# A change to a kernel

A Trainium2 kernel in raw Bass for eight cores. Each change is traced through the code before it is run; then its result is given, and at the end why.

## The inputs

From the reference program:

~~~python
D_MODEL = 1024
BATCH = 1
SEQ = 1024
DEPTH = 1
CHUNK = 64
LEFT_CHUNKS = 8
BAND = (LEFT_CHUNKS + 1) * CHUNK
REL_CLIP = 128
REL_TABLE = CHUNK + REL_CLIP
RWKV_HEAD_DIM = 64
RWKV_WIDTH = D_MODEL
RWKV_HEADS = RWKV_WIDTH // RWKV_HEAD_DIM
DECAY_LORA = 64
ICLR_LORA = 64
GATE_LORA = 160
RWKV_IN = 3 * RWKV_WIDTH + DECAY_LORA + ICLR_LORA + GATE_LORA
ATT_HEAD_DIM = 64
ATT_WIDTH = D_MODEL
ATT_HEADS = ATT_WIDTH // ATT_HEAD_DIM
IN_WIDTH = RWKV_IN + 3 * ATT_WIDTH + 2 * D_MODEL
MEM_TOKENS = 256
MEM_HEADS = 4
MEM_WIDTH = D_MODEL // 2
MEM_HEAD_DIM = MEM_WIDTH // MEM_HEADS
FFN_HIDDEN = ((8 * D_MODEL) // 3 + 255) // 256 * 256
NORM_EPS = 1e-6
GROUP_NORM_EPS = 64e-5
MASK_VALUE = -1e30
kernel_name = "hybrid_rwkv7_chunkattn_gated_block"
_drawn_inputs = setup_inputs
def setup_inputs(seed: int = 0) -> dict:
    key = jax.random.key(seed)
    ks = iter(jax.random.split(key, 48))
    def nrm(shape, scale):
        return jax.random.normal(next(ks), shape, jnp.float32) * scale
    def gain(width=D_MODEL):
        return 1.0 + nrm((DEPTH, width), 0.02)
    L = DEPTH
    return {
        "x": nrm((BATCH, SEQ, D_MODEL), 1.0),
        "mem": nrm((BATCH, MEM_TOKENS, D_MODEL), 1.0),
        "g_pre_mix": gain(),
        "g_post_mix": gain(),
        "w_in": nrm((L, D_MODEL, IN_WIDTH), D_MODEL ** -0.5),
        "shift_mix": jax.random.uniform(next(ks), (L, RWKV_IN), jnp.float32),
        "decay_base": jax.random.uniform(next(ks), (L, RWKV_WIDTH), jnp.float32, -6.0, -1.0),
        "decay_up": nrm((L, DECAY_LORA, RWKV_WIDTH), DECAY_LORA ** -0.5),
        "iclr_base": nrm((L, RWKV_WIDTH), 0.5),
        "iclr_up": nrm((L, ICLR_LORA, RWKV_WIDTH), ICLR_LORA ** -0.5),
        "gate_up": nrm((L, GATE_LORA, RWKV_WIDTH), GATE_LORA ** -0.5),
        "key_norm_scale": 0.85 + nrm((L, RWKV_WIDTH), 0.02),
        "key_iclr_scale": 1.0 + nrm((L, RWKV_WIDTH), 0.02),
        "bonus_scale": nrm((L, RWKV_HEADS, RWKV_HEAD_DIM), 0.1),
        "lnx_w": gain(RWKV_WIDTH),
        "lnx_b": nrm((L, RWKV_WIDTH), 0.02),
        "rel_bias": nrm((L, ATT_HEADS, REL_TABLE), 0.1),
        "w_branch_a": nrm((L, RWKV_WIDTH, D_MODEL), RWKV_WIDTH ** -0.5),
        "w_branch_b": nrm((L, ATT_WIDTH, D_MODEL), ATT_WIDTH ** -0.5),
        "w_out": nrm((L, D_MODEL, D_MODEL), D_MODEL ** -0.5),
        "g_pre_cross": gain(),
        "g_post_cross": gain(),
        "g_mem": gain(),
        "w_q_mem": nrm((L, D_MODEL, MEM_WIDTH), D_MODEL ** -0.5),
        "w_kv_mem": nrm((L, D_MODEL, 2 * MEM_WIDTH), D_MODEL ** -0.5),
        "w_o_mem": nrm((L, MEM_WIDTH, D_MODEL), MEM_WIDTH ** -0.5),
        "g_pre_ffn": gain(),
        "g_post_ffn": gain(),
        "w_ffn_in": nrm((L, D_MODEL, 2 * FFN_HIDDEN), D_MODEL ** -0.5),
        "w_ffn_out": nrm((L, FFN_HIDDEN, D_MODEL), FFN_HIDDEN ** -0.5),
    }
def setup_inputs(seed=0):
    import zlib
    import numpy as np
    out = dict(_drawn_inputs(seed))
    spreads = {}
    factors = {'g_post_mix': 3.771,
     'key_norm_scale': 3.572,
     'key_iclr_scale': 3.351,
     'lnx_w': 3.913,
     'lnx_b': 3.724,
     'rel_bias': 5.006,
     'g_pre_cross': 4.537,
     'g_post_cross': 12.656,
     'g_mem': 2.949,
     'g_pre_ffn': 3.923,
     'g_post_ffn': 26.455}
    for name, (base, spread) in spreads.items():
        noise = np.random.default_rng([zlib.crc32(name.encode()), seed]).standard_normal(out[name].shape)
        drawn = base * np.exp(spread * noise) if base else spread * noise
        out[name] = __import__('jax').numpy.asarray(drawn.astype(out[name].dtype))
    for name, factor in factors.items():
        out[name] = (out[name] * factor).astype(out[name].dtype)
    return out
~~~

## The kernel

This version passes the check below. Parts that the changes do not touch are left out, as marked.

~~~python
from contextlib import ExitStack
import numpy as np
import concourse.bass as bass
from concourse import mybir
F32 = mybir.dt.float32
F32R = mybir.dt.float32r
ALU = mybir.AluOpType
ACT = mybir.ActivationFunctionType
AX = mybir.AxisListType
P = 128
CORES = 8
D = 1024
SEQ = 1024
KT = D // P
NT = SEQ // P
HALF = 512
PAIRS = D // P
C = 64
NC = SEQ // C
OWN = SEQ - P
N = 64
# ... lines 22 to 25 left out
BAND = BANDT * P
# ... lines 27 to 30 left out
MEM = 256
MH = 4
FFN = 2816
FFT = FFN // P
FN = 352
EXP_HALF = 0.6065306597126334
EPS = 1e-6
GN_EPS = 64e-5
# ... lines 39 to 52 left out
Q_PRE = PAIRS * PP
# ... lines 54 to 59 left out
BLOCK_ORDER = [(name, i) for i in range(PAIRS) for name in PAIR_BLOCKS]
# ... lines 61 to 66 left out
RAWS, SPLITS = 2, 2
SQRT_SET, SIGMOID_SET, EXP_SET, SILU_SET = "sqrt_and_others", "sigmoid_and_others", "natural_log_exp_and_others", "silu_and_others"
# ... lines 69 to 89 left out
PLACES = {f"seq{n}": ["0"] for n in range(1, 15)}
# ... lines 91 to 107 left out
    scan, after = 1 <= i <= PAIRS, i >= 2
# ... lines 109 to 132 left out
    def sb(self, name, shape, dt=F32, ctx=None):
        return (ctx or self.ctx).enter_context(self.nc.sbuf_tensor(name, shape, dt))
    def sem(self, *names):
        found = [self.ctx.enter_context(self.nc.semaphore(n)) for n in names]
        return found if len(found) > 1 else found[0]
# ... lines 138 to 143 left out
        e.ident = e.consts[:, C_ID:C_ID + P]
# ... lines 145 to 148 left out
        e.sgate = e.sb("sig_gate", [P, 2, P])
        e.yb = e.sb("att_out", [P, PAIRS, P])
        e.sg = e.sb("gates", [P, 2, D])
        e.mem_k, e.mem_v = (e.sb(n, [P, SEQ]) for n in ("mem_k", "mem_v"))
        e.psum = ctx.enter_context(nc.psum_tensor("banks", [P, 8 * HALF], F32))
        e.ps = [e.psum[:, b * HALF:(b + 1) * HALF] for b in range(8)]
# ... lines 155 to 174 left out
        junk = e.sb("squares", [P, D], ctx=ctx)
        st = e.sb("stats", [P, 2, NT], ctx=ctx)
        ext = e.sb("ext", [2 * PAIRS, EXT], ctx=ctx)
        x_in = [e.sem(f"x_in{i}") for i in range(NT)]
        par_in, rel_in, squared, ms_made, sd_made, rs_made, x_normed, transposed, hi_made, lo_made, ext_made = e.sem(
            "par_in", "rel_in", "squared", "ms_made", "sd_made", "rs_made", "x_normed", "transposed", "hi_made", "lo_made", "ext_made")
        bank = lambda kt: e.ps[kt % 8]
        cols = lambda g: slice(g * HALF, (g + 1) * HALF)
# ... lines 183 to 268 left out
    done = sum(n for at, n in LEVELS_AT.items() if at < slot)
    return range(done, done + LEVELS_AT.get(slot, 0))
def mix_phase(e, mix):
    nc, d = e.nc, e.d
    sb = lambda name, shape, dt=F32: e.sb(name, shape, dt, mix)
# ... lines 274 to 296 left out
    st = sb("state", [P, 2, N])
    kT, vT, mask = (sb(n, [P, BAND]) for n in ("att_k", "att_v", "att_mask"))
    pr, bias = (sb(n, [P, 2, BAND]) for n in ("probs", "bias"))
    Bm = pr[:].rearrange("p j c -> p (j c)")[:, 0:SEQ].rearrange("p (t m) -> p t m", m=P)
    wide = lambda t: (t if isinstance(t, bass.AP) else t[:]).rearrange("p n k -> p (n k)")
    pT = [wide(T)[:, 0:BAND], wide(FA)[:, 0:BAND]]
    vtm = sb("att_v_tok", [P, BANDT, P])
    qT = sb("att_q", [P, P])
    top, less_top, sums, parts = (sb(n, [P, 2]) for n in ("att_max", "att_less_max", "att_sums", "att_parts"))
# ... lines 306 to 310 left out
    each = lambda ap, n: ap.rearrange("p (c t) -> p c t", t=1).broadcast_to([P, ap.shape[1], n])
# ... lines 312 to 345 left out
        for place in PLACES[name]:
            eng.wait_ge(filled[place], counts[place, name, i])
    def taken_out(eng, name, i):
        for place in PLACES[name]:
            eng.wait_ge(emptied[place], counts[place, name, i])
    def product_done(eng, name, i):
        place = PLACES[name][-1]
# ... lines 353 to 418 left out
        tt = nc.gpsimd.tensor_tensor
# ... lines 420 to 476 left out
    def _(pe):
        mm, tr = nc.tensor.matmul, nc.tensor.transpose
# ... lines 479 to 496 left out
        def step(name, i):
# ... lines 498 to 593 left out
            elif name in ("TV", "TB", "TQ", "TK"):
                src = {"TB": bt, "TK": kt_, "TQ": kq, "TV": vz}[name]
# ... lines 596 to 707 left out
    def _(act):
        go = nc.scalar.activation
# ... lines 710 to 726 left out
        def last_pair(name, i):
            part = int(name[-1]) if name[-1].isdigit() else 0
# ... lines 729 to 746 left out
        def scan(name, i):
            place = PLACES[name][0]
            filled_with(act, name, i)
            if name == "A":
                for q in range(BLK):
                    part = slice(q * B32, (q + 1) * B32)
# ... lines 753 to 769 left out
        def next_pair(name, i):
# ... lines 771 to 784 left out
            elif name in ("up0", "up1"):
                part = int(name[2])
# ... lines 787 to 847 left out
        def memory(name, i):
            part = int(name[-1]) if name[-1].isdigit() else 0
# ... lines 850 to 913 left out
    def _(vec):
        tt, ts, stt = nc.vector.tensor_tensor, nc.vector.tensor_scalar, nc.vector.scalar_tensor_tensor
        def shift(dst, mix_, name, i):
            src = two_of(name)
# ... lines 918 to 931 left out
        def last_pair(name, i):
            if name == "sc":
                vec.wait_ge(bias_masked, i)
                filled_with(vec, name, i)
                for j, place in ((0, U_), (1, "0")):
                    b = BANKS_OF[place][0]
                    nc.vector.tensor_tensor_reduce(out=pr[:, j], in0=e.psum[:, b * HALF:b * HALF + BAND], in1=bias[:, j], scale=1.0, scalar=-3e38, op0=ALU.add, op1=ALU.max,
                                                   accum_out=top[:, j:j + 1]).then_inc(emptied[place], 1)
# ... lines 940 to 968 left out
        def memory(name, i):
            part = int(name[-1]) if name[-1].isdigit() else 0
# ... lines 971 to 985 left out
        def levels(i, slot):
# ... lines 987 to 989 left out
            for s in cleared_at(slot):
                below, pairs = B32 - 1 - s, s // 2 + 1
                W = W_lane[:, 0:below * pairs].rearrange("p (i c) -> p i c", c=pairs)
                row = T_lane[:, s:s + 1, 0:pairs].broadcast_to([P, below, pairs])
# ... lines 994 to 997 left out
        def scan(name, i):
# ... lines 999 to 1007 left out
            elif name == "B":
                filled_with(vec, name, i)
                tt(Bs[:], by_chunk(two_of(name)), many(const(C_LOW, C), NB), ALU.mult).then_inc(emptied[T_], 1)
            elif name == "own":
                filled_with(vec, name, i)
                upto = const(C_UPEQ, C).rearrange("p (j a t) -> p j a t", j=1, a=1).broadcast_to([P, 2, 2, C])
                src = two_of(name).rearrange("p (j a t) -> p j a t", j=2, t=C)[:, :, 0:2]
                tt(own[:], src, upto, ALU.mult).then_inc(emptied[X_], 1)
# ... lines 1016 to 1026 left out
            elif name == "X32":
                filled_with(vec, name, i)
                ts(X32[:], by_chunk(two_of(name))[:, :, 0:B32], -1.0, None, ALU.mult).then_inc(emptied[T_], 1)
            elif name == "KE":
                filled_with(vec, name, i)
                taken_out(vec, "TK", i)
                tt(by_head(Km), by_head(Km), two_of(name).rearrange("p (j c k) -> p j c k", j=2, k=N), ALU.subtract).then_inc(emptied[X_], 1)
            elif name == "ownK":
                filled_with(vec, name, i)
                tt(Kr[:], own[:, :, 1], by_bank(two_of(name))[:, :, 0:C], ALU.subtract).then_inc(emptied[U_], 1)
            elif name == "ownQ":
                filled_with(vec, name, i)
                tt(Gr[:], by_bank(rt[:, (i - 1) % 2]), by_bank(two_of(name))[:, :, 0:C], ALU.subtract).then_inc(emptied[T_], 1)
            elif name == "QE":
                filled_with(vec, name, i)
                tt(GT[:].rearrange("p h c k -> p (h c) k"), many(const(C_EYE, N), NB), by_chunk(two_of(name)), ALU.subtract).then_inc(emptied[U_], 1)
            elif name == "H":
                filled_with(vec, name, i)
                scale = lam[:, (i - 1) % 3].rearrange("p (c h k) -> p h c k", h=2, k=1).broadcast_to([P, 2, NT, N])
                tt(H[:], two_of(name).rearrange("p (h c k) -> p h c k", h=2, k=N), scale, ALU.mult).then_inc(emptied[X_], 1)
        ts(om[:], e.par[:], -1.0, 1.0, ALU.mult, ALU.add).then_inc(om_made, 1)
# ... lines 1048 to 1076 left out
                if 1 <= i <= PAIRS:
                    levels(i, slot)
                for name in states[1:]:
                    state(name, i)
UNITS = [("wa", 8), ("wo", 8), ("cq", 4), ("co", 4)]
# ... lines 1082 to 1091 stand in the diff
    after = {}
    for k, u in enumerate(SPLIT_UNITS):
        if k >= SPLIT_RING:
            used = max([SPLIT_UNITS[k - SPLIT_RING]] + [w for w in WHOLE_UNITS if w <= u - RING])
            after.setdefault(used, []).append(k)
    return after
# ... lines 1098 to 1105 stand in the diff
        sb = lambda name, shape, dt=F32: e.sb(f"tail_{name}", shape, dt, ctx)
        ring = sb("w_ring", [P, RING, 2 * HALF])
# ... lines 1108 to 1137 stand in the diff
        width_of = lambda u: 2 * (FN if FFN_UNITS[0] <= u < FFN_UNITS[1] else HALF)
        def low_made(eng, k):
            eng.wait_ge(w_lo, k + 1)
        @block.sync
        def _(sp):
            def unit(u):
                if u >= RING:
                    if u - RING in WHOLE_UNITS:
                        sp.wait_ge(u_done, u - RING + 1)
                    else:
                        low_made(sp, SPLIT_UNITS.index(u - RING))
                f0, f1 = FFN_UNITS
                if f0 <= u < f1:
                    sp.dma_start(ring[:, u % RING, 0:2 * FN], d["ffn_units"][u - f0]).then_inc(u_in[u % RING], 16)
                else:
# ... lines 1153 to 1161 stand in the diff
            def unit(u, banks, lhs, width, kts, first, last_kt):
                to = e.ps[banks][:, 0:width]
                if u in WHOLE_UNITS:
                    pe.wait_ge(u_in[u % RING], 16 * (u // RING + 1))
                    for n, kt in enumerate(kts):
                        last = mm(to, lhs(kt), ring[:, u % RING, n * width:(n + 1) * width], start=kt == first, stop=kt == last_kt)
                else:
                    k = SPLIT_UNITS.index(u)
                    low_made(pe, k)
                    for n, kt in enumerate(kts):
                        hi, lo = lhs(kt)
                        w_high, w_low = (w[:, k % SPLIT_RING, n * width:(n + 1) * width] for w in (whi, wlo))
                        mm(to, hi, w_high, start=kt == first, stop=False)
# ... lines 1175 to 1186 stand in the diff
                        pe.wait_ge(ready, before + steps * (k // 4 + 1))
# ... lines 1188 to 1230 stand in the diff
                    pe.wait_ge(hidT_lo, n - 1)
                for k, t in enumerate(new_tiles(n)):
                    last = tr(e.ps[4 + n % 2][:, k * P:(k + 1) * P], hid[:, t * P:(t + 1) * P], e.ident)
                last.then_inc(hidT_mm, 1)
            for n in range(FFN // FN):
                if n >= 2:
                    pe.wait_ge(hid_made, n - 1)
# ... lines 1238 to 1252 stand in the diff
            def load_rows(rows, done):
                for n in rows:
                    act.dma_start(rowg[:, n % ROW_PLACES], bass.AP(tensor=d["g_rows"].tensor, offset=n * D, ap=[[0, P], [1, D]])).then_inc(done, 16)
            def split(k):
                u = SPLIT_UNITS[k]
                act.wait_ge(u_in[u % RING], 16 * (u // RING + 1))
# ... lines 1259 to 1343 stand in the diff
            def split(k):
                u = SPLIT_UNITS[k]
# ... lines 1346 to 1378 stand in the diff
            ts(gst[:, 0], gst[:, 0], -1.0 / N, None, ALU.mult).then_inc(gn, 1)
            gn_done("mean")
            tt(heads(y[:]), heads(y[:]), each(gst[:, 0], N), ALU.add).then_inc(gn, 1)
            gn_done("center")
# ... lines 1383 to 1442 stand in the diff
                vec.wait_ge(hidT_copied, n + 1)
# ... lines 1444 to 1466 stand in the diff
def units_of(w, width=HALF):
# ... lines 1468 to 1473 stand in the diff
    c[:, C_ID:C_ID + P] = r == t
    c[:, C_LOW:C_LOW + C] = t[:, :C] < r % C
    c[:, C_UPEQ:C_UPEQ + C] = r % C <= t[:, :C]
    c[:, C_EYE:C_EYE + N] = r % N == np.arange(N)[None, :]
# ... lines 1478 to 1481 left out
def inverse_start():
    row, pair = np.arange(B32)[:, None], np.arange(B32 // 2)[None, :]
    lanes = [row == 2 * pair + lane % B32 // NB for lane in range(P)]
    return np.stack(lanes).reshape(P, B32 * B32 // 2).astype(np.float32)
def attention_mask(core):
    row, col = np.arange(P)[:, None], np.arange(BAND)[None, :]
    seen = (col >= row // CH * CH) & (col < LEFT + (row // CH + 1) * CH) & (core * P + P - BAND + col >= 0)
    return np.where(seen, 0.0, MASKED).astype(np.float32)
def lay_out(i):
    a = {k: v[0] for k, v in i.items()}
    win = a["w_in"]
    cols = lambda s, n: win[:, s:s + n]
    base = 3 * D + 288
    r, k, v = (blocks_of(cols(n * D, D)) for n in range(3))
    aq, ak, av = (blocks_of(cols(base + n * D, D)) for n in range(3))
    lora = np.zeros((D, LORA_BLOCKS * P), win.dtype)
    lora[:, 0:288] = cols(3 * D, 288)
    by_name = {"k": k, "r": r, "v": v, "ak": ak, "av": av, "aq": aq}
# ... lines 1500 to 1506 stand in the diff
    gate_up[0], gate_up[1, :32] = a["gate_up"][:P], a["gate_up"][P:]
    lora_up = np.concatenate([a["decay_up"], a["iclr_up"]]).reshape(P, PAIRS, P).transpose(1, 0, 2)
    sm = a["shift_mix"]
    rows = np.stack([sm[0:D], sm[D:2 * D], sm[2 * D:3 * D], a["decay_base"], a["iclr_base"], a["key_norm_scale"], a["key_iclr_scale"], a["bonus_scale"].reshape(-1)])
# ... lines 1511 to 1538 left out
~~~

## The check

Each version is built for the chip and then run in the instruction-level simulator with its race detector on. The run must end, and the outputs must be finite and agree with the reference within bounds. A version can fail by a data race, a semaphore race, a deadlock, NaN or inf, wrong values, a read of memory that it has not written, or a refusal by the build. The simulator fills memory that was never written with NaN and refuses most reads of bytes that still belong to an earlier tile.

## Change 1, to the kernel above

~~~diff
--- before.py
+++ after.py
@@ -1082,10 +1082,11 @@
 UNITS += [(f"f{n}{s}", 4) for n in range(FFN // FN) for s in "gu"] + [("fd", FFT)]
 FIRST = {name: sum(k for _, k in UNITS[:n]) for n, (name, _) in enumerate(UNITS)}
 LAST = {name: FIRST[name] + k for name, k in UNITS}
+MIDDLE = {name: FIRST[name] + k // 2 for name, k in UNITS}
 N_UNITS = sum(k for _, k in UNITS)
 FFN_UNITS = (FIRST["f0g"], FIRST["fd"])
 RING, SPLIT_RING = 9, 4
-WHOLE = ("co",)
+WHOLE = ("cq", "co")
 SPLIT_UNITS = [u for name, k in UNITS if name not in WHOLE for u in range(FIRST[name], FIRST[name] + k)]
 WHOLE_UNITS = [u for name, k in UNITS if name in WHOLE for u in range(FIRST[name], FIRST[name] + k)]
 def splits_after():
@@ -1098,8 +1099,9 @@
 SPLITS_AFTER = splits_after()
 (ROW_LNW, ROW_LNB, ROW_POST_MIX, ROW_PRE_CROSS, ROW_POST_CROSS, ROW_PRE_FFN, ROW_POST_FFN) = range(7)
 GAIN_ROWS, ROW_PLACES = 7, 5
-NORM_ROWS = [n % ROW_PLACES for n in (ROW_POST_MIX, ROW_PRE_CROSS, ROW_POST_CROSS, ROW_PRE_FFN, ROW_POST_FFN)]
-GN_STEPS = ["sum", "mean", "center", "square", "var", "ms", "rs", "scale", "gain", "add"]
+GN_STEPS = ["sum", "mean", "center", "square", "var", "scale", "gain", "add"]
+(NORM_POST_MIX, NORM_PRE_CROSS, NORM_POST_CROSS, NORM_PRE_FFN, NORM_POST_FFN) = range(5)
+EARLY_DOWN = 4
 def tail_phase(e):
     nc, d = e.nc, e.d
     with ExitStack() as ctx:
@@ -1108,30 +1110,38 @@
         whi, wlo = (sb(n, [P, SPLIT_RING, 2 * HALF], F32R) for n in ("w_high", "w_low"))
         rowg = sb("gain_rows", [P, ROW_PLACES, D])
         x, tmp, mixed = (sb(n, [P, D]) for n in ("x_own", "scaled_rows", "merged"))
-        junk = tmp
+        both_gains, x_gained = sb("both_gains", [P, D]), sb("x_gained", [P, D])
         sg = e.sg
-        ahi, alo = (sb(n, [P, 2, KT, P], F32R) for n in ("act_high", "act_low"))
+        ahi, alo = (sb(n, [P, KT, P], F32R) for n in ("act_high", "act_low"))
+        hT = sb("cross_in_T", [P, KT, P])
         km, vm = e.mem_k[:].rearrange("p (h t) -> p h t", h=MH), e.mem_v[:].rearrange("p (t n) -> p t n", t=2)
-        q, qT, oT = sb("cross_q", [P, MH * P]), sb("cross_q_T", [P, MH, P]), sb("cross_out", [P, MH, P])
-        pr, pT = sb("cross_probs", [P, MH, MEM]), sb("cross_probs_T", [P, MH * 2, P])
+        qT, oT = sb("cross_q_T", [P, MH, P]), sb("cross_out", [P, MH, P])
+        pr, pT = sb("cross_probs", [P, MH, MEM]), sb("cross_probs_T", [P, MH, 2 * P])
         hid = sb("ffn_hidden", [P, FFN])
         gup = hid[:, 0:2 * D].rearrange("p (t d) -> p t d", t=2)
         hid_hi, hid_lo = (sb(n, [P, FFT, P], F32R) for n in ("ffn_hidden_high", "ffn_hidden_low"))
-        st, gst, sm = sb("stats", [P, 16]), sb("group_stats", [P, 4, 2 * PAIRS]), sb("cross_small", [P, 4, MH])
+        st, gst, sm = sb("norm_stats", [P, 5, 5]), sb("group_stats", [P, 4, 2 * PAIRS]), sb("cross_small", [P, 4, MH])
+        eps = sb("eps", [P, 2])
         u_in = [e.sem(f"u_in{s}") for s in range(RING)]
         w_hi, w_lo, bonus_made, y_gated, scaled_b = e.sem("u_high", "u_low", "bonus_made", "y_gated", "scaled_b")
         yT_lo, mT_lo, hT_lo, hidT_lo = e.sem("yT_low", "mT_low", "hT_low", "hidT_low")
         u_done, rows_in, rows_in2, rows_in3, gup_in, x_in, out_done = e.sem("u_done", "rows_in", "rows2_in", "rows3_in", "gup_in", "x_own_in", "out_done")
-        n_sq, n_ms, n_root, n_rs, n_scaled, x_made, xn_made = e.sem("n_sq", "n_ms", "n_root", "n_rs", "n_scaled", "residual_made", "xn_made")
-        gn, gn_root, gate_mm = e.sem("gn", "gn_root", "gate_mm")
+        eps_set, n_sq, x_made, hx_made, gains_made = e.sem("eps_set", "n_sq", "residual_made", "hx_made", "gains_made")
+        gained_rows, gained_u, out_made, final_gained = e.sem("gained_rows", "gained_u", "out_made", "final_gained")
+        gn, gn_ln, gn_root, gate_mm = e.sem("gn", "gn_ln", "gn_root", "gate_mm")
         yT_mm, yT_copied, merged, mT_mm, mT_copied, hT_mm, hT_copied = e.sem("yT_mm", "yT_copied", "merges", "mT_mm", "mT_copied", "hT_mm", "hT_copied")
-        q_copied, qT_mm, qT_copied, s_mm, s_max, s_exp, s_norm, pT_mm, pT_copied, o_mm, o_copied = e.sem(
-            "q_copied", "qT_mm", "qT_copied", "s_mm", "s_max", "s_exp", "s_norm", "pT_mm", "pT_copied", "o_mm", "o_copied")
+        cT_mm, cT_copied, q_mm, qT_copied, s_mm, s_max, s_exp, s_norm, pT_mm, pT_copied, o_mm, o_copied, s_sums = e.sem(
+            "cT_mm", "cT_copied", "q_mm", "qT_copied", "s_mm", "s_max", "s_exp", "s_norm", "pT_mm", "pT_copied", "o_mm", "o_copied", "s_sums")
         silu, hid_made, hidT_mm, hidT_copied = e.sem("silu_made", "hid_made", "hidT_mm", "hidT_copied")
         span = lambda b, n: e.psum[:, b * HALF:b * HALF + n]
         wide = lambda t: (t if isinstance(t, bass.AP) else t[:]).rearrange("p k t -> p (k t)")
         heads = lambda ap: ap.rearrange("p (h n) -> p h n", n=N)
         each = lambda ap, n: ap.rearrange("p (c t) -> p c t", t=1).broadcast_to([P, ap.shape[1], n])
+        half = lambda h: slice(h * HALF, (h + 1) * HALF)
+        gain_row = lambda n: rowg[:, n % ROW_PLACES]
+        s_bank, q_bank, pT_bank = (6, 7, 3, 2), (4, 5, 4, 5), (0, 1, 4, 5)
+        stat = lambda n, what: st[:, n, what:what + 1]
+        (SUM0, SUM1, BIAS, LOG, RS) = range(5)
         tiles_after = [(n + 1) * FN // P for n in range(FFN // FN)]
         new_tiles = lambda n: range(tiles_after[n - 1] if n else 0, tiles_after[n])
         block = ctx.enter_context(nc.Block())
@@ -1153,9 +1163,10 @@
                     sp.dma_start(ring[:, u % RING], d["units"][u if u < f0 else u - (f1 - f0)]).then_inc(u_in[u % RING], 16)
             for u in range(N_UNITS):
                 unit(u)
-            sp.wait_ge(x_made, 3)
-            sp.dma_start(e.out, x[:]).then_inc(out_done, 16)
-            sp.wait_ge(out_done, 16)
+            for h in range(2):
+                sp.wait_ge(out_made, h + 1)
+                sp.dma_start(e.out[:, half(h)], x[:, half(h)]).then_inc(out_done, 16)
+            sp.wait_ge(out_done, 32)
         @block.tensor
         def _(pe):
             mm, tr = nc.tensor.matmul, nc.tensor.transpose
@@ -1175,12 +1186,14 @@
                         mm(to, lo, w_high, start=False, stop=False)
                         last = mm(to, hi, w_low, start=False, stop=kt == last_kt)
                 last.then_inc(u_done, 1)
+            def gemm_unit(name, n, bank, lhs, kts):
+                side, k = divmod(n, kts // 2)
+                unit(FIRST[name] + n, bank + side, lhs, HALF, (2 * k, 2 * k + 1), 0, kts - 1)
             def gemm(name, bank, lhs, kts, ready=None, before=0):
-                for n in range(LAST[name] - FIRST[name]):
-                    k = n // 2
-                    if ready and n % 4 == 0:
-                        pe.wait_ge(ready, before + n // 4 + 1)
-                    unit(FIRST[name] + n, bank + n % 2, lhs, HALF, (2 * k, 2 * k + 1), 0, kts - 1)
+                for n in range(kts):
+                    if ready and n < kts // 2 and n % 2 == 0:
+                        pe.wait_ge(ready, before + n // 2 + 1)
+                    gemm_unit(name, n, bank, lhs, kts)
             def transposed(src, ready, before, done, steps=1):
                 for k in range(KT):
                     if k % 4 == 0:
@@ -1188,43 +1201,62 @@
                     last = tr(span(0, D)[:, k * P:(k + 1) * P], src[:, k * P:(k + 1) * P], e.ident)
                     if k % 4 == 3:
                         last.then_inc(done, 1)
-            place = lambda n: lambda kt: (ahi[:, n, kt], alo[:, n, kt])
+            place = lambda kt: (ahi[:, kt], alo[:, kt])
             pe.wait_ge(gup_in, 16)
             for h in range(2):
-                cols = slice(h * HALF, (h + 1) * HALF)
-                mm(e.ps[h], e.sgate[:, 0], gup[:, 0, cols], start=True, stop=False)
-                last = mm(e.ps[h], e.sgate[0:32, 1], gup[0:32, 1, cols], start=False, stop=True)
+                mm(e.ps[h], e.sgate[:, 0], gup[:, 0, half(h)], start=True, stop=False)
+                last = mm(e.ps[h], e.sgate[0:32, 1], gup[0:32, 1, half(h)], start=False, stop=True)
             last.then_inc(gate_mm, 1)
             transposed(e.y_tok, y_gated, 0, yT_mm)
-            gemm("wa", 2, place(0), KT, yT_lo)
+            gemm("wa", 2, place, KT, yT_lo)
             transposed(mixed, merged, 0, mT_mm, 2)
-            gemm("wo", 2, place(0), KT, mT_lo)
-            transposed(tmp, xn_made, 0, hT_mm)
-            for n in range(4):
-                if n % 2 == 0:
-                    pe.wait_ge(hT_lo, n // 2 + 1)
-                unit(FIRST["cq"] + n, 4, place(1), HALF, (2 * n, 2 * n + 1), 0, KT - 1)
-            pe.wait_ge(q_copied, 1)
+            gemm("wo", 2, place, KT, mT_lo)
+            transposed(tmp, hx_made, 0, cT_mm)
+            def queries(h):
+                if h >= 2:
+                    pe.wait_ge(qT_copied, h - 1)
+                for kt in range(KT):
+                    u = FIRST["cq"] + kt // 2
+                    if h == 0 and kt % 2 == 0:
+                        pe.wait_ge(u_in[u % RING], 16 * (u // RING + 1))
+                    if h == 0 and kt % 4 == 0:
+                        pe.wait_ge(cT_copied, kt // 4 + 1)
+                    last = mm(e.ps[q_bank[h]][:, 0:P], ring[:, u % RING, kt % 2 * HALF + h * P:kt % 2 * HALF + (h + 1) * P], hT[:, kt], start=kt == 0, stop=kt == KT - 1)
+                    if h == MH - 1 and kt % 2 == 1:
+                        last.then_inc(u_done, 1)
+                if h < MH - 1:
+                    last.then_inc(q_mm, 1)
+            def scores(h):
+                pe.wait_ge(qT_copied, h + 1)
+                if h == 2:
+                    pe.wait_ge(x_made, 1)
+                mm(e.ps[s_bank[h]][:, 0:MEM], qT[:, h], km[:, h], start=True, stop=True).then_inc(s_mm, 1)
+            def probs_T(h):
+                pe.wait_ge(s_norm, h + 1)
+                for t in range(2):
+                    last = tr(e.ps[pT_bank[h]][:, t * P:(t + 1) * P], pr[:, h, t * P:(t + 1) * P], e.ident)
+                last.then_inc(pT_mm, 1)
+            def attended(h):
+                pe.wait_ge(pT_copied, h + 1)
+                for t in range(2):
+                    last = mm(e.ps[6 + h // 2][:, h % 2 * P:(h % 2 + 1) * P], vm[:, t, h * P:(h + 1) * P], pT[:, h, t * P:(t + 1) * P], start=t == 0, stop=t == 1, skip_group_check=True)
+                last.then_inc(o_mm, 1)
+            queries(0)
+            queries(1)
             for h in range(MH):
-                last = tr(e.ps[5][:, h * P:(h + 1) * P], q[:, h * P:(h + 1) * P], e.ident)
-            last.then_inc(qT_mm, 1)
-            pe.wait_ge(qT_copied, 1)
+                scores(h)
+                if h + 2 < MH:
+                    queries(h + 2)
+            probs_T(0)
+            probs_T(1)
             for h in range(MH):
-                last = mm(span(6, 2 * HALF)[:, h * MEM:(h + 1) * MEM], qT[:, h], km[:, h], start=True, stop=True, skip_group_check=True)
-            last.then_inc(s_mm, 1)
-            pe.wait_ge(s_norm, 2)
-            for h in range(MH):
-                for t in range(2):
-                    last = tr(span(0, 2 * HALF)[:, (2 * h + t) * P:(2 * h + t + 1) * P], pr[:, h, t * P:(t + 1) * P], e.ident)
-            last.then_inc(pT_mm, 1)
-            pe.wait_ge(pT_copied, 1)
-            for h in range(MH):
-                for t in range(2):
-                    last = mm(e.ps[2][:, h * P:(h + 1) * P], vm[:, t, h * P:(h + 1) * P], pT[:, 2 * h + t], start=t == 0, stop=t == 1, skip_group_check=True)
-            last.then_inc(o_mm, 1)
-            pe.wait_ge(o_copied, 1)
-            gemm("co", 4, lambda kt: oT[:, kt], MH)
-            transposed(tmp, xn_made, 2, hT_mm)
+                attended(h)
+                if h + 2 < MH:
+                    probs_T(h + 2)
+            for n in range(MH):
+                pe.wait_ge(o_copied, 1 + n % 2)
+                gemm_unit("co", n, 4, lambda kt: oT[:, kt], MH)
+            transposed(tmp, hx_made, 2, hT_mm)
             def hidden_T(n):
                 pe.wait_ge(hid_made, n + 1)
                 if n >= 2:
@@ -1238,15 +1270,16 @@
                 for s, b in (("g", n % 2 * 2), ("u", n % 2 * 2 + 1)):
                     for k in range(4):
                         if n == 0 and s == "g" and k % 2 == 0:
-                            pe.wait_ge(hT_lo, 3 + k // 2)
-                        unit(FIRST[f"f{n}{s}"] + k, b, place(0), FN, (2 * k, 2 * k + 1), 0, KT - 1)
+                            pe.wait_ge(hT_lo, 1 + k // 2)
+                        unit(FIRST[f"f{n}{s}"] + k, b, place, FN, (2 * k, 2 * k + 1), 0, KT - 1)
                 if n:
                     hidden_T(n - 1)
-            hidden_T(FFN // FN - 1)
             for n in range(FFT):
-                k = n // 2
-                pe.wait_ge(hidT_lo, min(m for m in range(FFN // FN) if tiles_after[m] >= 2 * k + 2) + 1)
-                unit(FIRST["fd"] + n, 6 + n % 2, lambda kt: (hid_hi[:, kt], hid_lo[:, kt]), HALF, (2 * k, 2 * k + 1), 0, FFT - 1)
+                if n == EARLY_DOWN:
+                    hidden_T(FFN // FN - 1)
+                if n < FFT // 2:
+                    pe.wait_ge(hidT_lo, min(m for m in range(FFN // FN) if tiles_after[m] >= 2 * n + 2) + 1)
+                gemm_unit("fd", n, 6, lambda kt: (hid_hi[:, kt], hid_lo[:, kt]), FFT)
         @block.scalar
         def _(act):
             go = nc.scalar.activation
@@ -1259,85 +1292,84 @@
                 if k >= SPLIT_RING:
                     act.wait_ge(u_done, SPLIT_UNITS[k - SPLIT_RING] + 1)
                 go(whi[:, k % SPLIT_RING, 0:width_of(u)], ring[:, u % RING, 0:width_of(u)], ACT.Copy).then_inc(w_hi, 1)
-            def used(name):
-                for u in range(FIRST[name], LAST[name]):
+            def used(name, units=None):
+                for u in range(FIRST[name], LAST[name]) if units is None else [FIRST[name] + n for n in units]:
                     for k in SPLITS_AFTER.get(u, ()):
                         split(k)
-            def high_of(n, src, ready, before, done):
+            def high_of(src, ready, before, done):
                 for h in range(2):
-                    cols = slice(h * HALF, (h + 1) * HALF)
                     act.wait_ge(ready, before + h + 1)
-                    go(wide(ahi[:, n])[:, cols], src[:, cols], ACT.Copy).then_inc(done, 1)
-            def root(n):
-                act.wait_ge(n_ms, n + 1)
-                go(st[:, 5 + n:6 + n], st[:, n:n + 1], ACT.Sqrt).then_inc(n_root, 1)
-            def squares_of(n, src):
-                if n:
-                    act.wait_ge(n_sq, n)
-                go(junk[:], src, ACT.Square, accum_out=st[:, n:n + 1]).then_inc(n_sq, 1)
+                    go(wide(ahi)[:, half(h)], src[:, half(h)], ACT.Copy).then_inc(done, 1)
+            def factor(n, sums, bias):
+                act.wait_ge(n_sq, 4 * n + 2)
+                go(stat(n, LOG), sums, ACT.Ln, scale=1.0 / D, bias=bias).then_inc(n_sq, 1)
+                act.wait_ge(n_sq, 4 * n + 3)
+                go(stat(n, RS), stat(n, LOG), ACT.Exp, scale=-0.5).then_inc(n_sq, 1)
+            def factor_of_product(n, name, bank):
+                act.wait_ge(u_done, MIDDLE[name])
+                go(mixed[:, half(0)], span(bank, HALF), ACT.Square, accum_out=stat(n, SUM0)).then_inc(n_sq, 1)
+                act.wait_ge(n_sq, 4 * n + 1)
+                go(stat(n, BIAS), stat(n, SUM0), ACT.Identity, scale=1.0 / D, bias=eps[:, 0:1])
+                act.wait_ge(u_done, LAST[name])
+                go(mixed[:, half(1)], span(bank + 1, HALF), ACT.Square, accum_out=stat(n, SUM1)).then_inc(n_sq, 1)
+                factor(n, stat(n, SUM1), stat(n, BIAS))
+            def factor_of_residual(n):
+                act.wait_ge(x_made, n // 2 + 1)
+                go(mixed[:], x[:], ACT.Square, accum_out=stat(n, SUM1)).then_inc(n_sq, 2)
+                factor(n, stat(n, SUM1), eps[:, 0:1])
             act.dma_start(gup[:], d["gate_up2"]).then_inc(gup_in, 16)
             load_rows((ROW_LNB, ROW_LNW), rows_in)
-            nc.scalar.preload_act_table_set(SQRT_SET)
-            act.wait_ge(gn, GN_STEPS.index("ms") + 1)
-            go(gst[:, 2], gst[:, 1], ACT.Sqrt).then_inc(gn_root, 1)
+            nc.scalar.preload_act_table_set(EXP_SET)
+            act.wait_ge(eps_set, 2)
+            act.wait_ge(gn, GN_STEPS.index("var") + 1)
+            go(gst[:, 2], gst[:, 1], ACT.Ln, scale=1.0 / N, bias=eps[:, 1:2]).then_inc(gn_ln, 1)
+            act.wait_ge(gn_ln, 1)
+            go(gst[:, 3], gst[:, 2], ACT.Exp, scale=-0.5).then_inc(gn_root, 1)
             for k in range(SPLIT_RING):
                 split(k)
             act.dma_start(x[:], d["x_win"][OWN:, :]).then_inc(x_in, 16)
             load_rows((ROW_POST_MIX, ROW_PRE_CROSS, ROW_POST_CROSS), rows_in2)
-            high_of(0, span(0, D), yT_mm, 0, yT_copied)
+            high_of(span(0, D), yT_mm, 0, yT_copied)
             used("wa")
             act.wait_ge(y_gated, 2)
             load_rows(range(ROW_PLACES, GAIN_ROWS), rows_in3)
             act.wait_ge(u_done, LAST["wa"])
-            high_of(0, span(0, D), mT_mm, 0, mT_copied)
+            high_of(span(0, D), mT_mm, 0, mT_copied)
             used("wo")
-            act.wait_ge(u_done, LAST["wo"])
-            squares_of(0, span(2, D))
-            root(0)
-            act.wait_ge(x_made, 1)
-            squares_of(1, x[:])
-            root(1)
-            high_of(1, span(0, D), hT_mm, 0, hT_copied)
-            nc.scalar.preload_act_table_set(EXP_SET)
+            act.wait_ge(mT_mm, 2)
+            factor_of_product(NORM_POST_MIX, "wo", 2)
+            act.wait_ge(cT_mm, 1)
+            go(wide(hT)[:, half(0)], span(0, HALF), ACT.Copy).then_inc(cT_copied, 1)
+            factor_of_residual(NORM_PRE_CROSS)
+            for h in range(MH):
+                act.wait_ge(s_max, 2 * h + 2)
+                go(pr[:, h], e.ps[s_bank[h]][:, 0:MEM], ACT.Exp, scale=stat(NORM_PRE_CROSS, RS), bias=sm[:, 1, h:h + 1], accum_out=sm[:, 2, h:h + 1]).then_inc(s_exp, 1)
+            for h in range(MH):
+                act.wait_ge(pT_mm, h + 1)
+                go(pT[:, h], e.ps[pT_bank[h]][:, 0:2 * P], ACT.Copy).then_inc(pT_copied, 1)
             used("cq")
-            act.wait_ge(u_done, LAST["cq"])
-            go(q[:], e.ps[4], ACT.Copy, scale=float(P) ** -0.5).then_inc(q_copied, 1)
-            act.wait_ge(qT_mm, 1)
-            go(wide(qT), e.ps[5], ACT.Copy).then_inc(qT_copied, 1)
-            act.wait_ge(s_max, 2)
-            for h in range(MH):
-                go(pr[:, h], span(6, D)[:, h * MEM:(h + 1) * MEM], ACT.Exp, bias=sm[:, 1, h:h + 1], accum_out=sm[:, 2, h:h + 1]).then_inc(s_exp, 1)
-            act.wait_ge(pT_mm, 1)
-            go(wide(pT), span(0, D), ACT.Copy).then_inc(pT_copied, 1)
-            act.wait_ge(o_mm, 1)
-            go(wide(oT), e.ps[2], ACT.Copy).then_inc(o_copied, 1)
-            nc.scalar.preload_act_table_set(SQRT_SET)
+            factor_of_product(NORM_POST_CROSS, "co", 4)
+            high_of(span(0, D), hT_mm, 0, hT_copied)
             used("co")
-            act.wait_ge(u_done, LAST["co"])
-            squares_of(2, span(4, D))
-            root(2)
-            act.wait_ge(x_made, 2)
-            squares_of(3, x[:])
-            root(3)
+            used("f0g", (0,))
+            factor_of_residual(NORM_PRE_FFN)
             nc.scalar.preload_act_table_set(SILU_SET)
-            high_of(0, span(0, D), hT_mm, 2, hT_copied)
             def hidden_T(n):
                 of = new_tiles(n)
                 act.wait_ge(hidT_mm, n + 1)
                 go(hid_hi[:, of[0]:of[-1] + 1].rearrange("p k t -> p (k t)"), span(4 + n % 2, len(of) * P), ACT.Copy).then_inc(hidT_copied, 1)
             for n in range(FFN // FN):
-                used(f"f{n}g")
+                used(f"f{n}g", None if n else range(1, 4))
                 act.wait_ge(u_done, LAST[f"f{n}g"])
-                go(hid[:, n * FN:(n + 1) * FN], span(n % 2 * 2, FN), ACT.Silu).then_inc(silu, 1)
+                go(hid[:, n * FN:(n + 1) * FN], span(n % 2 * 2, FN), ACT.Silu, scale=stat(NORM_PRE_FFN, RS)).then_inc(silu, 1)
                 used(f"f{n}u")
                 if n:
                     hidden_T(n - 1)
+            nc.scalar.preload_act_table_set(EXP_SET)
+            used("fd", range(EARLY_DOWN - 2))
             hidden_T(FFN // FN - 1)
-            nc.scalar.preload_act_table_set(SQRT_SET)
-            used("fd")
-            act.wait_ge(u_done, LAST["fd"])
-            squares_of(4, span(6, D))
-            root(4)
+            used("fd", range(EARLY_DOWN - 2, FFT))
+            factor_of_product(NORM_POST_FFN, "fd", 6)
         @block.vector
         def _(vec):
             tt, ts, stt = nc.vector.tensor_tensor, nc.vector.tensor_scalar, nc.vector.scalar_tensor_tensor
@@ -1346,33 +1378,32 @@
                 part = slice(0, width_of(u))
                 vec.wait_ge(w_hi, k + 1)
                 tt(wlo[:, k % SPLIT_RING, part], ring[:, u % RING, part], whi[:, k % SPLIT_RING, part].bitcast(F32), ALU.subtract).then_inc(w_lo, 1)
-            def used(name, n=None):
-                for u in range(FIRST[name], LAST[name]) if n is None else [FIRST[name] + n]:
+            def used(name, units=None):
+                for u in range(FIRST[name], LAST[name]) if units is None else [FIRST[name] + n for n in units]:
                     for k in SPLITS_AFTER.get(u, ()):
                         split(k)
-            def low_of(n, src, high, before, done):
+            def low_of(src, high, before, done):
                 for h in range(2):
-                    cols = slice(h * HALF, (h + 1) * HALF)
                     vec.wait_ge(high, before + h + 1)
-                    tt(wide(alo[:, n])[:, cols], src[:, cols], wide(ahi[:, n])[:, cols].bitcast(F32), ALU.subtract).then_inc(done, 1)
-            def norm_scale(n):
-                vec.wait_ge(n_sq, n + 1)
-                ts(st[:, n:n + 1], st[:, n:n + 1], 1.0 / D, EPS, ALU.mult, ALU.add).then_inc(n_ms, 1)
-                vec.wait_ge(n_root, n + 1)
-                nc.vector.reciprocal(st[:, n:n + 1], st[:, 5 + n:6 + n]).then_inc(n_rs, 1)
-                vec.wait_ge(n_rs, n + 1)
-            def add_normed(n, src):
-                norm_scale(n)
-                stt(out=tmp[:], in0=src, scalar=st[:, n:n + 1], in1=rowg[:, NORM_ROWS[n]], op0=ALU.mult, op1=ALU.mult).then_inc(n_scaled, 1)
-                vec.wait_ge(n_scaled, n // 2 + 1)
-                tt(x[:], x[:], tmp[:], ALU.add).then_inc(x_made, 1)
-            def normed(n):
-                norm_scale(n)
+                    tt(wide(alo)[:, half(h)], src[:, half(h)], wide(ahi)[:, half(h)].bitcast(F32), ALU.subtract).then_inc(done, 1)
+            def next_input(n, name, bank):
                 for h in range(2):
-                    cols = slice(h * HALF, (h + 1) * HALF)
-                    stt(out=tmp[:, cols], in0=x[:, cols], scalar=st[:, n:n + 1], in1=rowg[:, NORM_ROWS[n], cols], op0=ALU.mult, op1=ALU.mult).then_inc(xn_made, 1)
+                    vec.wait_ge(u_done, (MIDDLE, LAST)[h][name])
+                    if h == 0:
+                        vec.wait_ge(gains_made, n + 2)
+                    tt(tmp[:, half(h)], span(bank + h, HALF), both_gains[:, half(h)], ALU.mult).then_inc(gained_rows, 1)
+                vec.wait_ge(n_sq, 4 * n + 4)
+                for h in range(2):
+                    vec.wait_ge(gained_rows, n + h + 1)
+                    stt(out=tmp[:, half(h)], in0=tmp[:, half(h)], scalar=stat(n, RS), in1=x_gained[:, half(h)], op0=ALU.mult, op1=ALU.add).then_inc(hx_made, 1)
+            def residual(n, bank, row):
+                tt(mixed[:], span(bank, D), gain_row(row), ALU.mult).then_inc(gained_u, 1)
+                vec.wait_ge(gained_u, n // 2 + 1)
+                stt(out=x[:], in0=mixed[:], scalar=stat(n, RS), in1=x[:], op0=ALU.mult, op1=ALU.add).then_inc(x_made, 1)
             def gn_done(name):
                 vec.wait_ge(gn, GN_STEPS.index(name) + 1)
+            nc.vector.memset(eps[:, 0:1], EPS).then_inc(eps_set, 1)
+            nc.vector.memset(eps[:, 1:2], GN_EPS).then_inc(eps_set, 1)
             y = e.y_tok
             nc.vector.reduce_sum(gst[:, 0], heads(y[:]), AX.X).then_inc(gn, 1)
             gn_done("sum")
@@ -1383,60 +1414,73 @@
             tt(tmp[:], y[:], y[:], ALU.mult).then_inc(gn, 1)
             gn_done("square")
             nc.vector.reduce_sum(gst[:, 1], heads(tmp[:]), AX.X).then_inc(gn, 1)
-            gn_done("var")
-            ts(gst[:, 1], gst[:, 1], 1.0 / N, GN_EPS, ALU.mult, ALU.add).then_inc(gn, 1)
             vec.wait_ge(gn_root, 1)
-            nc.vector.reciprocal(gst[:, 3], gst[:, 2]).then_inc(gn, 1)
-            gn_done("rs")
             tt(heads(y[:]), heads(y[:]), each(gst[:, 3], N), ALU.mult).then_inc(gn, 1)
             vec.wait_ge(rows_in, 16 * 2)
             gn_done("scale")
-            tt(y[:], y[:], rowg[:, ROW_LNW], ALU.mult).then_inc(gn, 1)
+            tt(y[:], y[:], gain_row(ROW_LNW), ALU.mult).then_inc(gn, 1)
             vec.wait_ge(bonus_made, 2)
             gn_done("gain")
             tt(y[:], y[:], mixed[:], ALU.add).then_inc(gn, 1)
             vec.wait_ge(gate_mm, 1)
-            vec.wait_ge(gn, len(GN_STEPS))
+            gn_done("add")
             for h in range(2):
-                cols = slice(h * HALF, (h + 1) * HALF)
-                tt(y[:, cols], span(h, HALF), y[:, cols], ALU.mult).then_inc(y_gated, 1)
+                tt(y[:, half(h)], span(h, HALF), y[:, half(h)], ALU.mult).then_inc(y_gated, 1)
             for k in range(SPLIT_RING):
                 split(k)
-            low_of(0, span(0, D), yT_copied, 0, yT_lo)
+            low_of(span(0, D), yT_copied, 0, yT_lo)
             for h in range(2):
-                cols = slice(h * HALF, (h + 1) * HALF)
-                tt(sg[:, 1, cols], span(4 + h, HALF), sg[:, 1, cols], ALU.mult).then_inc(scaled_b, 1)
+                tt(sg[:, 1, half(h)], span(4 + h, HALF), sg[:, 1, half(h)], ALU.mult).then_inc(scaled_b, 1)
             used("wa")
-            vec.wait_ge(u_done, LAST["wa"])
-            vec.wait_ge(scaled_b, 2)
             for h in range(2):
-                cols = slice(h * HALF, (h + 1) * HALF)
-                tt(mixed[:, cols], span(2 + h, HALF), sg[:, 0, cols], ALU.mult).then_inc(merged, 1)
+                vec.wait_ge(u_done, (MIDDLE, LAST)[h]["wa"])
+                vec.wait_ge(scaled_b, h + 1)
+                tt(mixed[:, half(h)], span(2 + h, HALF), sg[:, 0, half(h)], ALU.mult).then_inc(merged, 1)
                 vec.wait_ge(merged, 2 * h + 1)
-                tt(mixed[:, cols], mixed[:, cols], sg[:, 1, cols], ALU.add).then_inc(merged, 1)
-            low_of(0, span(0, D), mT_copied, 0, mT_lo)
+                tt(mixed[:, half(h)], mixed[:, half(h)], sg[:, 1, half(h)], ALU.add).then_inc(merged, 1)
+            low_of(span(0, D), mT_copied, 0, mT_lo)
             used("wo")
-            vec.wait_ge(x_in, 16)
-            vec.wait_ge(rows_in2, 16 * 3)
-            add_normed(0, span(2, D))
-            vec.wait_ge(x_made, 1)
-            normed(1)
-            low_of(1, span(0, D), hT_copied, 0, hT_lo)
+            next_input(NORM_POST_MIX, "wo", 2)
+            vec.wait_ge(cT_mm, 2)
+            nc.vector.tensor_copy(wide(hT)[:, half(1)], span(1, HALF)).then_inc(cT_copied, 1)
+            residual(NORM_POST_MIX, 2, ROW_POST_MIX)
+            def query(h):
+                if h < MH - 1:
+                    vec.wait_ge(q_mm, h + 1)
+                else:
+                    vec.wait_ge(u_done, LAST["cq"])
+                ts(qT[:, h], e.ps[q_bank[h]][:, 0:P], float(P) ** -0.5, None, ALU.mult).then_inc(qT_copied, 1)
+            def largest(h):
+                vec.wait_ge(s_mm, h + 1)
+                nc.vector.reduce_max(sm[:, 0, h:h + 1], e.ps[s_bank[h]][:, 0:MEM], AX.X).then_inc(s_max, 1)
+                vec.wait_ge(s_max, 2 * h + 1)
+                vec.wait_ge(n_sq, 4 * NORM_PRE_CROSS + 4)
+                ts(sm[:, 1, h:h + 1], sm[:, 0, h:h + 1], stat(NORM_PRE_CROSS, RS), -1.0, ALU.mult, ALU.mult).then_inc(s_max, 1)
+            def probabilities(h):
+                vec.wait_ge(s_exp, h + 1)
+                nc.vector.reciprocal(sm[:, 3, h:h + 1], sm[:, 2, h:h + 1]).then_inc(s_sums, 1)
+                vec.wait_ge(s_sums, h + 1)
+                ts(pr[:, h], pr[:, h], sm[:, 3, h:h + 1], None, ALU.mult).then_inc(s_norm, 1)
+            query(0)
+            query(1)
+            largest(0)
+            query(2)
+            largest(1)
+            query(3)
+            largest(2)
+            probabilities(0)
+            largest(3)
+            for h in range(1, MH):
+                probabilities(h)
+            for g in range(2):
+                vec.wait_ge(o_mm, 2 * g + 2)
+                nc.vector.tensor_copy(wide(oT[:, 2 * g:2 * g + 2]), e.ps[6 + g][:, 0:2 * P]).then_inc(o_copied, 1)
             used("cq")
-            vec.wait_ge(s_mm, 1)
-            nc.vector.reduce_max(sm[:, 0], span(6, D).rearrange("p (h m) -> p h m", m=MEM), AX.X).then_inc(s_max, 1)
-            vec.wait_ge(s_max, 1)
-            ts(sm[:, 1], sm[:, 0], -1.0, None, ALU.mult).then_inc(s_max, 1)
-            vec.wait_ge(s_exp, MH)
-            nc.vector.reciprocal(sm[:, 3], sm[:, 2]).then_inc(s_norm, 1)
-            vec.wait_ge(s_norm, 1)
-            tt(pr[:], pr[:], each(sm[:, 3], MEM), ALU.mult).then_inc(s_norm, 1)
+            next_input(NORM_POST_CROSS, "co", 4)
+            low_of(span(0, D), hT_copied, 0, hT_lo)
             used("co")
-            vec.wait_ge(rows_in3, 16 * 2)
-            add_normed(2, span(4, D))
-            vec.wait_ge(x_made, 2)
-            normed(3)
-            low_of(0, span(0, D), hT_copied, 2, hT_lo)
+            used("f0g", (0,))
+            residual(NORM_POST_CROSS, 4, ROW_POST_CROSS)
             def hidden_T(n):
                 of = new_tiles(n)
                 part = lambda t: t[:, of[0]:of[-1] + 1].rearrange("p k t -> p (k t)")
@@ -1444,23 +1488,39 @@
                 tt(part(hid_lo), span(4 + n % 2, len(of) * P), part(hid_hi).bitcast(F32), ALU.subtract).then_inc(hidT_lo, 1)
             for n in range(FFN // FN):
                 part = hid[:, n * FN:(n + 1) * FN]
-                used(f"f{n}g")
+                used(f"f{n}g", None if n else range(1, 4))
                 used(f"f{n}u")
                 if n:
                     hidden_T(n - 1)
                 vec.wait_ge(silu, n + 1)
                 vec.wait_ge(u_done, LAST[f"f{n}u"])
-                tt(part, span(n % 2 * 2 + 1, FN), part, ALU.mult).then_inc(hid_made, 1)
+                stt(out=part, in0=span(n % 2 * 2 + 1, FN), scalar=stat(NORM_PRE_FFN, RS), in1=part, op0=ALU.mult, op1=ALU.mult).then_inc(hid_made, 1)
+            used("fd", range(EARLY_DOWN - 2))
             hidden_T(FFN // FN - 1)
-            used("fd")
-            add_normed(4, span(6, D))
+            used("fd", range(EARLY_DOWN - 2, FFT))
+            for h in range(2):
+                vec.wait_ge(u_done, (MIDDLE, LAST)[h]["fd"])
+                tt(tmp[:, half(h)], span(6 + h, HALF), gain_row(ROW_POST_FFN)[:, half(h)], ALU.mult).then_inc(final_gained, 1)
+            vec.wait_ge(n_sq, 4 * NORM_POST_FFN + 4)
+            for h in range(2):
+                vec.wait_ge(final_gained, h + 1)
+                stt(out=x[:, half(h)], in0=tmp[:, half(h)], scalar=stat(NORM_POST_FFN, RS), in1=x[:, half(h)], op0=ALU.mult, op1=ALU.add).then_inc(out_made, 1)
         @block.gpsimd
         def _(pool):
             tt = nc.gpsimd.tensor_tensor
             tt(heads(mixed[:]), heads(e.v_own[:]), each(e.bonus[:], N), ALU.mult).then_inc(bonus_made, 1)
             pool.wait_ge(rows_in, 16 * 2)
             pool.wait_ge(bonus_made, 1)
-            tt(mixed[:], mixed[:], rowg[:, ROW_LNB], ALU.add).then_inc(bonus_made, 1)
+            tt(mixed[:], mixed[:], gain_row(ROW_LNB), ALU.add).then_inc(bonus_made, 1)
+            pool.wait_ge(rows_in2, 16 * 3)
+            tt(both_gains[:], gain_row(ROW_POST_MIX), gain_row(ROW_PRE_CROSS), ALU.mult).then_inc(gains_made, 1)
+            pool.wait_ge(x_in, 16)
+            tt(x_gained[:], x[:], gain_row(ROW_PRE_CROSS), ALU.mult).then_inc(gains_made, 1)
+            pool.wait_ge(hx_made, 2)
+            pool.wait_ge(rows_in3, 16 * 2)
+            tt(both_gains[:], gain_row(ROW_POST_CROSS), gain_row(ROW_PRE_FFN), ALU.mult).then_inc(gains_made, 1)
+            pool.wait_ge(x_made, 1)
+            tt(x_gained[:], x[:], gain_row(ROW_PRE_FFN), ALU.mult).then_inc(gains_made, 1)
 def blocks_of(w):
     k, n = w.shape
     return w.reshape(k // P, P, n // P, P).transpose(2, 1, 0, 3)
@@ -1468,6 +1528,8 @@
     k, n = w.shape
     u = w.reshape(k // (2 * P), 2, P, n // width, width).transpose(0, 3, 2, 1, 4)
     return u.reshape(-1, P, 2 * width)
+def by_side(w):
+    return np.concatenate([units_of(w[:, n:n + HALF]) for n in range(0, w.shape[1], HALF)])
 def constants():
     c = np.zeros((P, C_N), np.float32)
     r, t = np.arange(P)[:, None], np.arange(P)[None, :]
@@ -1500,7 +1562,7 @@
     pairs = np.stack([by_name[n] for n in PAIR_BLOCKS], 1).reshape(-1, P, KT, P)
     w_ffn, w_kv = a["w_ffn_in"], a["w_kv_mem"]
     mix_units = [units_of(cols(base + 3 * D, D)), units_of(cols(base + 4 * D, D)), units_of(a["w_branch_b"])]
-    units = [units_of(a["w_branch_a"]), units_of(a["w_out"]), units_of(a["w_q_mem"]), units_of(a["w_o_mem"]), units_of(a["w_ffn_out"])]
+    units = [by_side(a["w_branch_a"]), by_side(a["w_out"]), units_of(a["w_q_mem"]), by_side(a["w_o_mem"]), by_side(a["w_ffn_out"])]
     ffn = np.stack([w_ffn[:, :FFN].reshape(D, FFN // FN, FN), w_ffn[:, FFN:].reshape(D, FFN // FN, FN)], 2).reshape(D, 2 * FFN)
     ffn_units = units_of(ffn, FN).reshape(KT // 2, 2 * FFN // FN, P, 2 * FN).transpose(1, 0, 2, 3).reshape(-1, P, 2 * FN)
     gate_up = np.zeros((2, P, D), win.dtype)
~~~

### Trace

1. Hunks in order.
   - Constants: `MIDDLE`, `WHOLE = ("cq", "co")`, shorter `GN_STEPS`, `EARLY_DOWN`.
   - Buffers: `both_gains`, `x_gained`, `hT`, `eps`, `norm_stats`; `ahi`/`alo` lose a plane; `q` goes.
   - Semaphores: `n_sq`, `hx_made`, `gains_made`, `gained_rows`, `gained_u`, `cT_mm`, `cT_copied`, `q_mm`, `s_sums`, `out_made`, `final_gained`.
   - SP: output in two halves.
   - PE: output side by side in `gemm_unit`, per-head cross attention on banks 0 to 7, early down projection.
   - ACT: Ln/Exp factors, squares into `mixed`, half of the `hT` copy, scale operands.
   - DVE: `next_input`, `residual`, per-head queries and softmax, the other half of the `hT` copy.
   - Pool: gain products.
   - Host: `by_side` layout.

2. Layout. `divmod(n, kts // 2)` with kts = 8 gives side 0 for n = 0..3 and side 1 for n = 4..7. `by_side` stores the four k units of columns 0..511 first, so unit n matches. `MIDDLE["wa"]` = 4 and `MIDDLE["wo"]` = 12 mark side 0 finished. For fd, `FFT // 2` = 11 units per side. cq remains one 512-wide side with four units, and `queries` reads `kt % 2 * HALF + h * P`, which matches `units_of`.

3. Weight splits. wa is 0..7, wo 8..15, cq 16..19, co 20..23, f0g 24..27. Split k = 16 (unit 24) is keyed by 12. k = 17, 18, 19 have whole units 16, 17, 18 as keys. k = 20..23 are keyed by 24..27. Does a user deadlock? ACT and DVE both run `used("cq")` before PE needs f0g, and `queries(3)` raises `u_done` four times to 20. For fd, the first two keys supply units fd+4 and fd+5, while PE calls `hidden_T(7)` before unit fd+4. Units 0..3 need `hidT_lo` for at most tile 8, which is m = 2. No cycle is found.

4. Group norm. DVE increments give sum 1, mean 2, center 3, square 4, var 5. ACT waits for 5 and `eps_set` 2, takes Ln, waits `gn_ln`, then Exp. Scale, gain and add are 6, 7, 8, and each wait agrees. The value is (sum/N + eps)^-0.5, as before.

5. `n_sq`. A product norm adds 1 + 1 + 1 + 1 and a residual norm 2 + 1 + 1, so every norm ends at 4n + 4. All increments are from ACT. The unincremented write of `stat(n, BIAS)` stands before the second Square; the Trainium skill (ScalarE/VectorE queue passage in PSUM) calls the queue strict FIFO, and the wait for 4n + 2 is on that later Square. Whether FIFO covers completion there is less plainly stated; this is a minor doubt.

6. Bank reads at wo. ACT: `act.wait_ge(u_done, MIDDLE[name])`, then Square of `span(2, HALF)`. DVE: the same `u_done` value plus `gains_made` 2, then `tt(tmp..., span(bank + h, HALF), ...)`. Does anything order these two? Nothing does until `n_sq` 4, which follows DVE's first reads. The same holds for banks 4/5 and 6/7. The page "PSUM — Partial Sum Buffer" of the Trainium skill says two engines reading one bank and quadrant together also collide. Both are reads, so the bytes have no ordering conflict; whether the check reports it is not shown. It stays a real hazard on the chip.

7. Gain products. Pool makes `both_gains` (1) and `x_gained` (2) after rows and x arrive. DVE waits `n + 2` = 2, then 4 for n = 2. The second Pool round waits `hx_made` 2, `rows_in3` and `x_made` 1, so old readers are finished. DVE's second `residual` overwrites `x` only after `gains_made` 4 and `n_sq` 12. These close. `gained_rows` waits are 1, 2 and then 3, 4; `gained_u` 1 and 2.

8. The cross input copy. PE raises `cT_mm` once after transposes of bank 0 and once after bank 1. ACT runs `act.wait_ge(cT_mm, 1)` and `go(wide(hT)[:, half(0)], ...).then_inc(cT_copied, 1)`. DVE runs `vec.wait_ge(cT_mm, 2)` and `tensor_copy(wide(hT)[:, half(1)], ...).then_inc(cT_copied, 1)`. PE waits `pe.wait_ge(cT_copied, kt // 4 + 1)`: 1 at kt = 0 and 2 at kt = 4.
   Can the value 1 be supplied by DVE rather than ACT? DVE depends only on `cT_mm` 2, a PE increment. PE's second group of transposes waits for the second `hx_made`, which DVE makes, and neither path includes ACT's copy. No DVE wait before its own copy names `cT_copied` or anything ACT issues after ACT's copy. The increments are therefore unordered.
   If ACT is slow, DVE's increment satisfies the wait for 1 and the kt = 0 matmul reads `hT[:, 0]`, in half 0, before ACT writes it. The usual schedule may put ACT first, since its bank is ready earlier, but no semaphore enforces that. The wait for 2 is sound, because it needs both.

9. Do other split semaphores have this shape? `o_copied`, `qT_copied`, `s_max` and `hx_made` are DVE only; `pT_copied` and `s_exp` are ACT only. `out_done` is awaited at 32, the full sum, and `eps_set` at 2. `cT_copied` is the only partial wait fed by two compute engines in the printed tail.

10. Attention banks. `scores` use 6, 7, 3, 2; banks 3 and 2 are guarded by `x_made` 1. Queries use 4, 5, 7, 5: `q_bank` is `(4, 5, 7, 5)`?
    Correction: the printed tuple is `q_bank = (4, 5, 4, 5)` (third of `s_bank, q_bank, pT_bank = (6, 7, 3, 2), (4, 5, 4, 5), (0, 1, 4, 5)` order). Head 2 waits `qT_copied` 1 and head 3 waits 2, so the old contents are copied. `probs_T` on 4 and 5 follows `query(2)` and `query(3)` on DVE through `s_norm`. `attended` on 6 and 7 follows the exponentials through `s_norm`. Output banks 4 and 5 follow `pT_copied` 3 and 4.

11. The Silu scale. ACT's Exp writes `stat(NORM_PRE_FFN, RS)` and raises `n_sq` to 16. The first Silu reads it with `scale=stat(NORM_PRE_FFN, RS)` after `act.wait_ge(u_done, LAST["f0g"])` = 28. Does that wait reach back to the Exp? Units 24..27 use splits 16..19, all issued before it, so no. A table load and three copies stand between, but no ACT wait on `n_sq` 16. VectorE's page of the Trainium skill reports stale same-engine scalar operands and that one intervening op removed the effect; a detector may still call this an unordered read. In contrast, the attention Exp is covered, since DVE waits `n_sq` 8 before `s_max`.

12. Weighing. No deadlock, layout error or unwritten read follows from the counts. Step 8 is ambiguous by construction on every schedule: two engines' unordered increments can meet the wait for 1. Step 6 is earlier but has only reads, and step 11 is later and has intervening instructions. The forecast is a semaphore race on `cT_copied`, with a data-race report as the main alternative.

Verdict before the run: it fails with a semaphore race (chance of passing: 8 in 100).

### Result

The version failed with a data race.

~~~text
PsumBankConflict: PSUM bank conflict (core 0): DVE READ(banks) and the earlier Activation READ(banks) both use PSUM bank 2, partitions 0-31, and nothing orders them: the earlier instruction is Activation instruction #522 and engine DVE is only synchronized with Activation instructions through #521.
Prior Instruction I-10829 : ACT Activation wait:S[u_done]>=12 out=[dt.float32@tail_merged_set:[[1024, 128], [1, 512]], dt.float32@tail_norm_stats_set:[[25, 128], [1, 1]]] in=[dt.float32@banks_set+1024:[[4096, 128], [1, 512]], 0, 1, 0] func=ActivationFunctionType.Square  update:S[n_sq]++1
Current Instruction I-11262 : DVE TensorTensor wait:S[gains_made]>=2 out=[dt.float32@tail_scaled_rows_set:[[1024, 128], [1, 512]]] in=[dt.float32@banks_set+1024:[[4096, 128], [1, 512]], dt.float32@tail_both_gains_set:[[1024, 128], [1, 512]]] op=AluOpType.mult  update:S[gained_rows]++1
~~~

## Trying a fix

Step 6 found this. The message's bank 2 is `span(2, HALF)` at wo: Activation's Square waits for `u_done` 12, and DVE's product into `tail_scaled_rows` through `gains_made` 2 has no wait on `n_sq`. The co and fd reads repeat it; steps 8 and 11 need waits too.

~~~diff
--- before.py
+++ after.py
@@ -1354,4 +1354,5 @@
             used("f0g", (0,))
             factor_of_residual(NORM_PRE_FFN)
+            act.wait_ge(n_sq, 4 * NORM_PRE_FFN + 4)
             nc.scalar.preload_act_table_set(SILU_SET)
             def hidden_T(n):
@@ -1389,5 +1390,5 @@
             def next_input(n, name, bank):
                 for h in range(2):
-                    vec.wait_ge(u_done, (MIDDLE, LAST)[h][name])
+                    vec.wait_ge(n_sq, 4 * n + h + 1)
                     if h == 0:
                         vec.wait_ge(gains_made, n + 2)
@@ -1443,4 +1444,5 @@
             next_input(NORM_POST_MIX, "wo", 2)
             vec.wait_ge(cT_mm, 2)
+            vec.wait_ge(cT_copied, 1)
             nc.vector.tensor_copy(wide(hT)[:, half(1)], span(1, HALF)).then_inc(cT_copied, 1)
             residual(NORM_POST_MIX, 2, ROW_POST_MIX)
@@ -1500,5 +1502,5 @@
             used("fd", range(EARLY_DOWN - 2, FFT))
             for h in range(2):
-                vec.wait_ge(u_done, (MIDDLE, LAST)[h]["fd"])
+                vec.wait_ge(n_sq, 4 * NORM_POST_FFN + h + 1)
                 tt(tmp[:, half(h)], span(6 + h, HALF), gain_row(ROW_POST_FFN)[:, half(h)], ALU.mult).then_inc(final_gained, 1)
             vec.wait_ge(n_sq, 4 * NORM_POST_FFN + 4)
~~~

Each DVE product now follows the Square of its own bank, and that Square already follows the matmuls. DVE's `cT_copied` increment follows ACT's, so PE's wait for 1 means half 0. The first Silu follows its scale. ACT reaches both Squares and its copy without needing the waiting DVE instructions, so no cycle appears. The counts 4n + 1 and 4n + 2 are raised in order. The remaining risk is a hidden fault in the left-out lines or the numerical bounds. Chance of passing: 85 in 100.

The patched version passed the check.

The run confirms that the four edits together pass; nothing ran on a chip. The `n_sq` waits cure the bank conflicts at wo, co and fd, giving up only the overlap of each product with the Square of its own bank. The `cT_copied` wait also ends the overlap of the two `hT` copies, which separate semaphores would keep. No run tested the edits for steps 8 and 11 alone, so neither fault is proven by a run. One sentence of the try is too broad: ACT's copy does need DVE's waiting products at wo, through `hx_made` and `cT_mm` 1. The Squares for which those products wait are issued by ACT before the copy, so there is still no cycle.

## Why change 1 failed

The deciding rule is in the PSUM page of the Trainium skill: two engines on one bank and quadrant must be ordered, even when both read. Before the change, `norm_scale` made DVE wait for `n_sq`, which ACT's Square raises, before `add_normed` read the product's banks. The new `next_input` and the fd loop put their first reads ahead of any such wait.

On a chip the harm comes if the reads overlap: that page reports `PSUM_COLLISION` and wrong data for a ScalarE read together with a VectorE read.

The trace in hindsight. Step 6 had the pair exactly and kept it as a hazard on the chip, but left open whether the check reports it: "Both are reads, so the bytes have no ordering conflict; whether the check reports it is not shown." The result reports it as a data race, and the page cited in that step includes reads against reads.

Step 12 put step 8's `cT_copied` race first although it lies after step 6 on both engines. By the code step 8 is a real second fault: DVE's increment is ordered neither after PE's wait for 1 nor after ACT's increment. The failing run stopped before it, and no run shows it alone.

Step 10's "7" in `q_bank` was a misreading, corrected there; the correction calls `q_bank` third in the printed assignment, but it is the second of the three tuples. Step 5 left the completion of the `stat(n, BIAS)` write as a minor doubt; the patched version keeps that line and passes. Step 11's missing wait for `n_sq` 16 was a fair doubt. The patched version adds the wait, so the runs do not show whether the check would have reported its absence.

To carry over. When a change lets ACT and DVE read one matmul result as soon as `u_done` arrives, check that one engine waits for the other wherever both touch the same PSUM bank and quadrant. The rule holds for any two accesses by different engines there, and two reads need an order too.
